# A change to a kernel

A Trainium2 kernel in raw Bass. Each change is traced through the code before it is run; then its result is given, and at the end why.

## The inputs

From the reference program:

~~~python
D_MODEL = 1024
BATCH = 1
SEQ = 256
DEPTH = 2
EPS = 1e-6
HEAD_DIM = 64
ATT_HEADS = 4
ATT_WIDTH = ATT_HEADS * HEAD_DIM
DILATED_PATTERNS = ((128, 1), (512, 4), (2048, 16))
ATT_BLOCK = 128
REL_BUCKETS = 32
REL_MAX_DISTANCE = 2048
GLA_HEADS = 4
GLA_DK = 64
GLA_DV = 128
GLA_RANK = 16
GLA_TAU = 16.0
GLA_CHUNK = 64
CONV_CH = 256
CONV_WIDTH = 3
MIX_WIDTH = ATT_WIDTH + GLA_HEADS * GLA_DV + CONV_CH
SPLIT_SIZES = (ATT_WIDTH, ATT_WIDTH, ATT_WIDTH,
               GLA_HEADS * GLA_DK, GLA_HEADS * GLA_DK,
               GLA_HEADS * GLA_DV, GLA_HEADS * GLA_DV,
               GLA_RANK,
               CONV_CH, CONV_CH, CONV_CH)
IN_COLS = 3 * ATT_WIDTH + 2 * GLA_HEADS * GLA_DK + 2 * GLA_HEADS * GLA_DV + GLA_RANK + 3 * CONV_CH
FFN_DENSE = 2816
N_EXPERTS = 8
TOP_K = 2
FFN_EXPERT = 3584
N_DENSE = (DEPTH + 1) // 2
N_MOE = DEPTH // 2
kernel_name = "hybrid_dilated_gla_shortconv_moe"
_drawn_inputs = setup_inputs
def setup_inputs(seed: int = 0) -> dict:
    key = jax.random.key(seed)
    ks = jax.random.split(key, 20)
    f32 = jnp.float32
    def nrm(k, shape, fan_in):
        return jax.random.normal(k, shape, f32) * fan_in ** -0.5
    def gain(k, shape):
        return 1.0 + 0.02 * jax.random.normal(k, shape, f32)
    return {
        "x": jax.random.normal(ks[0], (BATCH, SEQ, D_MODEL), f32),
        "w_mix_in": nrm(ks[1], (DEPTH, D_MODEL, IN_COLS), D_MODEL),
        "w_mix_out": nrm(ks[2], (DEPTH, MIX_WIDTH, D_MODEL), MIX_WIDTH),
        "g_mix": gain(ks[3], (DEPTH, D_MODEL)),
        "rel_bias": 0.2 * jax.random.normal(ks[4], (REL_BUCKETS, ATT_HEADS), f32),
        "gla_w_gate": nrm(ks[5], (DEPTH, GLA_RANK, GLA_HEADS * GLA_DK), GLA_RANK),
        "gla_b_gate": 0.1 * jax.random.normal(ks[6], (DEPTH, GLA_HEADS * GLA_DK), f32),
        "gla_g_norm": gain(ks[7], (DEPTH, GLA_DV)),
        "conv_w": nrm(ks[8], (DEPTH, CONV_WIDTH, CONV_CH), CONV_WIDTH),
        "g_ffn": gain(ks[9], (DEPTH, D_MODEL)),
        "ffn_w1": nrm(ks[10], (N_DENSE, D_MODEL, FFN_DENSE), D_MODEL),
        "ffn_w3": nrm(ks[11], (N_DENSE, D_MODEL, FFN_DENSE), D_MODEL),
        "ffn_w2": nrm(ks[12], (N_DENSE, FFN_DENSE, D_MODEL), FFN_DENSE),
        "moe_router": nrm(ks[13], (N_MOE, D_MODEL, N_EXPERTS), D_MODEL),
        "moe_w1": nrm(ks[14], (N_MOE, N_EXPERTS, D_MODEL, FFN_EXPERT), D_MODEL),
        "moe_w3": nrm(ks[15], (N_MOE, N_EXPERTS, D_MODEL, FFN_EXPERT), D_MODEL),
        "moe_w2": nrm(ks[16], (N_MOE, N_EXPERTS, FFN_EXPERT, D_MODEL), FFN_EXPERT),
        "g_final": gain(ks[17], (D_MODEL,)),
    }
def setup_inputs(seed=0):
    import zlib
    import numpy as np
    out = dict(_drawn_inputs(seed))
    spreads = {}
    factors = {}
    for name, (base, spread) in spreads.items():
        noise = np.random.default_rng([zlib.crc32(name.encode()), seed]).standard_normal(out[name].shape)
        drawn = base * np.exp(spread * noise) if base else spread * noise
        out[name] = __import__('jax').numpy.asarray(drawn.astype(out[name].dtype))
    for name, factor in factors.items():
        out[name] = (out[name] * factor).astype(out[name].dtype)
    return out
~~~

## The kernel

This version passes the check below. Parts that the changes do not touch are left out, as marked.

~~~python
from contextlib import ExitStack
import numpy as np
import concourse.bass as bass
from concourse import mybir
F32 = mybir.dt.float32
F32R = mybir.dt.float32r
I32 = mybir.dt.int32
U8 = mybir.dt.uint8
ALU = mybir.AluOpType
ACT = mybir.ActivationFunctionType
AX = mybir.AxisListType.X
ds = bass.ds
P = 128
D = 1024
SEQ = 256
NT = SEQ // P
KD = D // P
# ... lines 18 to 24 left out
EXPERTS = 8
F_DENSE = 2816
F_EXPERT = 3584
FC = 512
BLOCK = 2048
LEVELS = 7
GROUPS = 3
# ... lines 32 to 34 left out
SWEEPS = -(-(SEQ - 32 * LIGHT) // CAP) + 1
# ... lines 36 to 61 left out
BASE = [0, N_MIX + N_DENSE_BLOCKS]
DENSE0 = N_MIX
MOE0 = BASE[1] + N_MIX
SLOTS = 6
RAW_FIXED = 3
# ... lines 67 to 73 stand in the diff
        return MIX_IN[m][1] * MIX_IN[m][3]
    return BLOCK
def raw_plan():
    slot, use, before, count, last = {}, {}, {}, [0] * SLOTS, [None] * SLOTS
# ... lines 78 to 84 left out
def shape_constants():
    c = np.zeros((P, K_COLS), np.float32)
    c[:, K_ID:K_ID + P] = np.eye(P)
    s, t = np.meshgrid(np.arange(P), np.arange(P), indexing="ij")
    masks = np.zeros((P, LEVELS * P), np.int32)
    for level in range(LEVELS):
        half = 1 << level
        mid = t // (2 * half) * (2 * half) + half
        between = np.where(t >= mid, (s >= mid) & (s <= t), (s > t) & (s < mid))
        c[:, K_LEV + level * P:K_LEV + (level + 1) * P] = between
        masks[:, level * P:(level + 1) * P] = (s // (2 * half) == t // (2 * half)) & (s < mid) & (t >= mid)
    c[:, K_LEV + 7 * P:K_LEV + 8 * P] = s > t
    c[:, K_LEV + 8 * P:K_LEV + 9 * P] = s <= t
# ... lines 98 to 103 stand in the diff
    d = np.maximum(dist, 0)
    ratio = np.log(np.maximum(d, 1).astype(np.float32) / exact) / np.float32(np.log(REL_MAX_DISTANCE / exact))
    large = np.minimum(exact + (ratio * (REL_BUCKETS - exact)).astype(np.int32), REL_BUCKETS - 1)
    onehot[np.where(d < exact, d, large), np.arange(512)] = 1.0
    held = sum(((dist >= 0) & (dist % dil == 0) & (dist // dil <= win // dil)).astype(np.int32)
               for win, dil in DILATED_PATTERNS)
    onehot[REL_BUCKETS] = np.where(held > 0, np.log(np.maximum(held, 1)), FAR)
    return c, masks, onehot
def trunk(nc, x_in, w_mix_in, w_mix_out, g_mix, rel_bias, gla_w_gate, gla_b_gate, gla_g_norm, conv_w,
          g_ffn, ffn_w1, ffn_w3, ffn_w2, moe_router, moe_w2, g_final, moe_up,
          g_cols_in, consts_in, masks_in, onehot_in, out):
    raw_slot, raw_use, raw_before = raw_plan()
    ctx = ExitStack()
    with ctx:
        at = [(nc.sbuf_base + 31) // 32 * 32]
        def place(name, cols, dt=F32, offset=None):
            size = 1 if dt == U8 else 4
            where = at[0] if offset is None else offset
            t = nc.alloc_sbuf_tensor_at(name, [P, cols], dt, offset=where)
            if offset is None:
                at[0] += (cols * size + 31) // 32 * 32
            return t
# ... lines 126 to 132 left out
            wlo.append(place(f"wlo{i}", BLOCK, F32R))
        x = place("x", NT * D)
        h_at = at[0]
# ... lines 136 to 142 stand in the diff
        masks = place("masks", LEVELS * P, U8)
        small = place("small", 224)
        router_at = at[0]
        router = place("router", 16 * KD, F32R)
# ... lines 147 to 152 left out
        f_lo = place("f_lo", KD * SEQ, F32R)
# ... lines 154 to 180 left out
        setup_sums = place("setup_sums", 9 * P, offset=base["qT"])
# ... lines 182 to 191 left out
        at[0] = ffn_arena
# ... lines 193 to 198 left out
        at[0] = ffn_arena
# ... lines 200 to 202 left out
        gate = [place(f"gate{i}", GROUPS * 256) for i in range(2)]
# ... lines 204 to 211 left out
        ones_r = place("ones_r", P, F32R, offset=masks_at)
# ... lines 213 to 226 left out
        logit = small[:, 88:104]
# ... lines 228 to 230 left out
        chosen = nc.alloc_sbuf_tensor_at("chosen", [P, 16], F32R, offset=router_at + 256)
        router_parts = router[:].rearrange("p (k i e) -> p k i e", k=KD, i=2)
        router_whole = setup_router[:].rearrange("p (k e) -> p k e", k=KD)
        small2 = nc.alloc_sbuf_tensor_at("small2", [P, 64], F32, offset=max(mix_end, dense_end, moe_end))
        assert max(mix_end, dense_end, moe_end) + 64 * 4 + 512 + 64 + 32 <= nc.sbuf_usable_end
        gates, place1, most = small2[:, 0:16], small2[:, 16:32], small2[:, 48:49]
# ... lines 237 to 240 left out
        limit = small[:, 32:40]
        ones = nc.alloc_sbuf_tensor_at("ones", [P, P], F32, offset=max(mix_end, dense_end, moe_end) + 320)
        psum = ctx.enter_context(nc.psum_tensor("psum", [P, 8 * 512], F32))
# ... lines 244 to 249 stand in the diff
        hi_ready, lo_ready, block_used = sem("hi_ready"), sem("lo_ready"), sem("block_used")
        raw_first, hi_first, lo_first = sem("raw_first"), sem("hi_first"), sem("lo_first")
        bias_spread, out_half = sem("bias_spread"), sem("out_half")
        warm_set, g_ps = sem("warm_set"), sem("g_ps")
        x_loaded = [sem(f"x_loaded{t}") for t in range(NT)]
        consts_loaded, tables_loaded, params_loaded = sem("consts_loaded"), sem("tables_loaded"), sem("params_loaded")
        hot_loaded, first_gains, gains_loaded = sem("hot_loaded"), sem("first_gains"), sem("gains_loaded")
        gate_loaded = sem("gate_loaded")
        bias_ps, bias_sb, bias_stored, bias_loaded = (sem(n) for n in ("bias_ps", "bias_sb", "bias_stored", "bias_loaded"))
        ones_set, power_set, router_split = sem("ones_set"), sem("power_set"), sem("router_split")
        router_scaled = sem("router_scaled")
        masks_set, c_ps, c_sb, sums_set = sem("masks_set"), sem("c_ps"), sem("c_sb"), sem("sums_set")
        x_ready, squares, means, roots, h_ready = (sem(n) for n in ("x_ready", "squares", "means", "roots", "h_ready"))
        hT_ps, hT_hi, hT_ready = sem("hT_ps"), sem("hT_hi"), sem("hT_ready")
        q_ps, glr_ps, gq_ps, z_ps = (sem(n) for n in ("q_ps", "glr_ps", "gq_ps", "z_ps"))
        qk_sb, glr_sb, cin_sb, gqk_sb, av_sb, ln_sb = (sem(n) for n in ("qk_sb", "glr_sb", "cin_sb", "gqk_sb", "av_sb", "ln_sb"))
        log_ready, log_cast, log_split = sem("log_ready"), sem("log_cast"), sem("log_split")
        e_ps, decay_sb, level_sb, s_ps, s_sb = (sem(n) for n in ("e_ps", "decay_sb", "level_sb", "s_ps", "s_sb"))
        att_ps, logits_sb, top_sb, exp_sb, prob_ready = (sem(n) for n in ("att_ps", "logits_sb", "top_sb", "exp_sb", "prob_ready"))
        pT_ps, pT_sb, atto_ps = sem("pT_ps"), sem("pT_sb"), sem("atto_ps")
        gv_ps, gv_sb, gr_ps, gr_sb, gr_silu = (sem(n) for n in ("gv_ps", "gv_sb", "gr_ps", "gr_sb", "gr_silu"))
        conv_sb, o_ps, sq8_sb, ms8_sb, rs8_sb, go_sb, go_ps, out_ps = (
            sem(n) for n in ("conv_sb", "o_ps", "sq8_sb", "ms8_sb", "rs8_sb", "go_sb", "go_ps", "out_ps"))
# ... lines 273 to 285 stand in the diff
        rel_set = sem("rel_set")
        act_step, dve_step = sem("act_step"), sem("dve_step")
        stored = sem("stored")
        def ident():
            return consts[:, K_ID:K_ID + P]
# ... lines 291 to 295 left out
        def quarter(f, j, t):
            return f[:, 4 * j * SEQ:4 * (j + 1) * SEQ].rearrange("p (k s) -> p k s", k=4)[:, :, t * P:(t + 1) * P]
# ... lines 298 to 300 left out
        def blocks_done(sweep, p, turn=0):
            return PER_EXPERT * turn + (RING + PER_SWEEP * sweep + 2 * 4 + p + 1)
        def y_count(sweep, e, turn=0):
            return turn + ((EXPERTS + 1) * sweep + e)
        def groups(sweep, p):
            return LIGHT if p in LIGHT_PLACES and sweep == 0 else GROUPS
# ... lines 307 to 340 left out
        def _(sp):
            def fill(n, src, rows, cols, turn=0, per=0, uses=0):
                s = raw_slot[n]
                before = raw_before[n]
                dst = raw[s][:, 0:rows * cols].rearrange("p (k c) -> p k c", k=rows)
                until = None if before is None else sp.lower_val(per * turn + before + 1)
                load = sp.dma_start(dst, src)
                if until is not None:
                    load.wait_op(lo_ready, until, "sem-ge")
# ... lines 350 to 352 left out
            def mixer(l):
                b = BASE[l]
                w = ktiles(w_mix_in[l])
                for i, (c, nc_, k, nk) in enumerate(MIX_IN):
                    if l == 0 and i == 0:
                        sp.dma_start(raw[raw_slot[0]][:, 0:4 * nc_].rearrange("p (k c) -> p k c", k=4),
                                     w[:, 0:4, c:c + nc_]).then_inc(raw_first, 16)
                        sp.dma_start(raw[raw_slot[0]][:, 4 * nc_:8 * nc_].rearrange("p (k c) -> p k c", k=4),
# ... lines 361 to 367 stand in the diff
                for i, r in enumerate(OUT_ROWS):
                    fill(b + N_IN + i, ktiles(wo[r:r + 2 * P, :]), 2, D)
            def dense_chunk(c, turn):
                n = DENSE0 + 6 * c
                cols = ds(turn * FC + c * FC, FC)
                for i, w in enumerate((ffn_w1, ffn_w3)):
                    for k in range(2):
                        if c == 0 and i == 1 and k == 1:
                            sp.wait_ge(mix_ready, 4)
                        fill(n + 2 * i + k, ktiles(w[0])[:, 4 * k:4 * k + 4, cols], 4, FC, turn, 6)
                for k in range(2):
                    rows = ffn_w2[0][ds(turn * FC + (c * FC + 2 * P * k), 2 * P), :]
                    fill(n + 4 + k, ktiles(rows), 2, D, turn, 6)
            def free_pair(f):
                pair = f // 2
                if pair in (0, 1):
                    sp.wait_ge(lo_ready, MOE0 - 2 * (1 - pair))
                elif 2 <= pair < 5:
                    sp.wait_ge(block_used, MOE0 - SLOTS + 1 + (pair - 2))
                elif 5 <= pair < 5 + ARENA // 2:
                    sp.wait_ge(go_ps, 4)
                elif 5 + ARENA // 2 <= pair < 8 + ARENA // 2:
                    sp.wait_ge(block_used, MOE0 - SLOTS + 1 + (pair - 2 - ARENA // 2))
                elif pair == RING // 2 - 1:
                    sp.wait_ge(go_ps, 4)
                    sp.wait_ge(logit_ps, 1)
                return ring[ring_slot(f)], f + 2
            def load_up(f, who, turn, j, some=None):
                nk = 1 if j < STEPS - 1 else 2
                for b in (some or range(KD // nk))[::2]:
                    to, until = free_pair(f + b)
                    src = moe_up[ds(who, 1), (8 * j + b) // 2]
                    sp.dma_start(to[:, :], src.rearrange("e p c -> p (e c)")
                                 ).wait_op(moe_used, until, "sem-ge").then_inc(moe_full[ring_slot(f + b)], 16)
            def load_down(f, who, turn, j):
                w = moe_w2[0].rearrange("e (n p k) d -> n p e k d", p=P, k=4)
                for b in range(0, QUARTER[j] // 64, 2):
                    to, until = free_pair(f + b)
                    src = w[2 * j + b // 2, :, ds(who, 1)].rearrange("p e k d -> p (e k d)")
                    sp.dma_start(to[:, :], src
                                 ).wait_op(moe_used, until, "sem-ge").then_inc(moe_full[ring_slot(f + b)], 16)
            def expert(sweep, e, who, turn=0, last=False):
# ... lines 410 to 419 left out
                if sweep == 0 and isinstance(turn, int):
                    sp.wait_ge(count_sb, 1)
# ... lines 422 to 433 left out
            sp.dma_start(g_row[0:1, :], g_mix[0:1, :]).then_inc(first_gains, 16)
            for t in range(NT):
                sp.dma_start(x[:, t * D:(t + 1) * D], x_in[0, t * P:(t + 1) * P, :]).then_inc(x_loaded[t], 16)
            sp.dma_start(consts[:, 0:P], consts_in[:, 0:P]).then_inc(consts_loaded, 16)
# ... lines 438 to 449 left out
            sp.wait_ge(count_sb, 1)
            count = sp.value_load(most_int[0:1, 0:1], min_val=0, max_val=SEQ)
            with sp.If(count > CAP):
                for sweep in range(1, SWEEPS):
                    sweep_experts(sweep)
                sp.wait_ge(h_ready, 12)
            for t in range(NT):
                sp.wait_ge(h_ready, 8 + t + 1)
                sp.dma_start(out[0, t * P:(t + 1) * P, :], h[:, t * D:(t + 1) * D]).then_inc(stored, 16)
            sp.wait_ge(stored, 16 * NT)
        @block.gpsimd
        def _(pool):
# ... lines 462 to 481 left out
            pool.dma_start(setup_masks[:], masks_in).then_inc(params_loaded, 16)
            pool.dma_start(conv_k, conv_w).then_inc(params_loaded, 16)
            pool.dma_start(gnorm, gla_g_norm).then_inc(params_loaded, 16)
# ... lines 485 to 490 stand in the diff
            pool.dma_start(bias_once, setup_bias[0:NH, :]).then_inc(bias_stored, 16)
            pool.wait_ge(bias_stored, 16)
            pool.dma_start(bias_dram, bass.AP(tensor=bias_once.tensor, offset=bias_once.offset, ap=[[0, P], [1, NH * 512]])
# ... lines 494 to 519 left out
            pool.wait_ge(count_sb, 1)
            count = pool.value_load(most_int[0:1, 0:1], min_val=0, max_val=SEQ)
# ... lines 522 to 526 left out
        def _(act):
            def split(n, turn=0, per=0):
# ... lines 529 to 534 left out
                nc.scalar.copy(whi[w][:, 0:size], raw[s][:, 0:size]).then_inc(hi_ready, 1)
# ... lines 536 to 542 left out
            def turn_hi(i, t):
                for j in range(2):
                    act.wait_ge(hT_ps, 4 * i + 2 * t + j + 1)
                    nc.scalar.copy(quarter(f_hi, j, t), four(bank[2 * t + j])).then_inc(hT_hi, 1)
            step = [0]
            def link(ins):
                step[0] += 1
                ins.then_inc(act_step, 1)
                act.wait_ge(act_step, step[0])
            def mixer(l):
                b = BASE[l]
                act.wait_ge(gr_ps, l + 1)
                nc.scalar.copy(gr[:, 0:512], bank[4][:]).then_inc(gr_sb, 1)
                act.wait_ge(block_used, b + 1)
                nc.scalar.copy(av[:], bank[5][:]).then_inc(av_sb, 1)
                split(b + 6)
                act.wait_ge(block_used, b + 3)
                nc.scalar.copy(gr[:, 512:1024], bank[6][:]).then_inc(gr_sb, 1)
# ... lines 561 to 564 left out
                nc.scalar.copy(glr[0:RANK, :], bank[2][0:RANK, 0:256]).then_inc(glr_sb, 1)
                act.wait_ge(block_used, b + 5)
                nc.scalar.copy(cin[:], bank[3][:]).then_inc(cin_sb, 1)
# ... lines 568 to 571 left out
                nc.scalar.copy(qT[:], bank[0][:]).then_inc(qk_sb, 1)
                act.wait_ge(block_used, b + 7)
                nc.scalar.copy(kT[:], bank[1][:]).then_inc(qk_sb, 1)
# ... lines 575 to 581 left out
                nc.scalar.copy(log_hi[:], log_a[:]).then_inc(log_cast, 1)
                act.wait_ge(gv_ps, l + 1)
                nc.scalar.copy(gv[:, 0:512], bank[5][:]).then_inc(gv_sb, 1)
# ... lines 585 to 593 left out
                nc.scalar.copy(gv[:, 512:1024], bank[6][:]).then_inc(gv_sb, 1)
# ... lines 595 to 608 left out
                nc.scalar.copy(gkT[:], bank[5][:]).then_inc(gqk_sb, 1)
                for j in range(3):
                    act.wait_ge(pT_ps, 3 * l + j + 1)
                    nc.scalar.copy(pT[:, 512 * j:512 * (j + 1)], bank[j][:]).then_inc(pT_sb, 1)
# ... lines 613 to 622 left out
                nc.scalar.copy(f_hi[:, 0:512], bank[0][:]).then_inc(mix_hi, 1)
                act.wait_ge(conv_sb, l + 1)
                nc.scalar.copy(f_hi[:, 512:1024], cy[:]).then_inc(mix_hi, 1)
# ... lines 626 to 639 left out
                    act.wait_ge(go_ps, 2 * l + j + 1)
                    nc.scalar.activation(f_hi[:, 1024 + 512 * j:1536 + 512 * j], bank[4 + j][:], ACT.Copy,
                                         scale=gnorm[:, l:l + 1]).then_inc(mix_hi, 1)
                if l == 0:
# ... lines 644 to 649 stand in the diff
                turn_hi(2 * l + 1, 1)
                if l:
                    act.wait_ge(hT_ready, 14)
# ... lines 653 to 656 left out
            def d_gT(c, t, turn=0, width=FC):
                act.wait_ge(gT_ps, 2 * turn + 2 * c + t + 1)
                nc.scalar.copy(gT_hi[t][:, 0:width], bank[2 * t][:, 0:width]).then_inc(gT_h, 1)
# ... lines 660 to 692 left out
            def gathered(sweep, p):
                v = gathering(sweep, p)
                act.wait_ge(xe_ps, 2 * v + 1)
                if p in (-1, EXPERTS - 2):
                    nc.scalar.copy(xe[0][:, 0:4 * CAP], bank[3 if p < 0 else 0][:, 0:4 * CAP]).then_inc(xe_act, 1)
                    return
                for i in range(2):
                    to = xe[i][:, 0:4 * CAP].rearrange("p (b k c) -> p b k c", b=2, k=2)
                    ins = nc.scalar.copy(to, two_rows(0, 2, i))
                ins.then_inc(xe_act, 1)
            def expert(sweep, e, turn=0, last=False):
                for j, p in enumerate((-1, 7, 19, 27)):
                    silu(sweep, j, p, e, turn, groups(sweep, e))
                if last:
                    n = groups(sweep, e) - 1
                    act.wait_ge(down_end, sweep + 1)
                    nc.scalar.copy(y_hi[:, 0:256 * n], bank[6][:, 0:256 * n]).then_inc(y_sb, 1)
                    act.wait_ge(moe_used, blocks_done(sweep, PER_EXPERT * e + 33))
                    nc.scalar.copy(y_hi[:, 256 * n:256 * (n + 1)], bank[7][:, 0:256]).then_inc(y_sb, 1)
# ... lines 712 to 716 left out
                nc.scalar.copy(rows_of(y_hi, n), down_rows(n)).then_inc(y_sb, 1)
# ... lines 718 to 725 left out
            nc.scalar.copy(whi[0][:, 0:1024], raw[raw_slot[0]][:, 0:1024]).then_inc(hi_first, 1)
            turn_hi(0, 0)
            act.wait_ge(raw_full[raw_slot[0]], 16)
            nc.scalar.copy(whi[0][:, 1024:2048], raw[raw_slot[0]][:, 1024:2048]).then_inc(hi_ready, 1)
            turn_hi(0, 1)
            act.wait_ge(bias_ps, 1)
            nc.scalar.copy(setup_bias[0:NH, :], bank[4][0:NH, :]).then_inc(bias_sb, 1)
# ... lines 733 to 737 left out
            nc.scalar.copy(router_parts[:, :, 0, :], router_whole).then_inc(router_split, 1)
# ... lines 739 to 746 left out
            act.wait_ge(logit_ps, 1)
            for t in range(NT):
                act.wait_ge(roots, 6 + t + 1)
                act.wait_ge(h_ready, 6 + t + 1)
                nc.scalar.activation(xn[:, t * D:(t + 1) * D], h[:, t * D:(t + 1) * D], ACT.Copy,
                                     scale=rs[:, t:t + 1]).then_inc(xn_ready, 1)
            act.wait_ge(gdiff_sb, 1)
            nc.scalar.activation(gexp, gdiff, ACT.Exp).then_inc(gexp_sb, 1)
# ... lines 755 to 757 left out
            act.wait_ge(count_sb, 1)
# ... lines 759 to 765 left out
        def _(dve):
            step = [0]
            def link(ins):
                step[0] += 1
                ins.then_inc(dve_step, 1)
                dve.wait_ge(dve_step, step[0])
            def split(n, turn=0, per=0):
# ... lines 773 to 775 left out
                nc.vector.tensor_tensor(wlo[w][:, 0:size], raw[s][:, 0:size], whi[w][:, 0:size].bitcast(F32),
                                        ALU.subtract).then_inc(lo_ready, 1)
            def rest(dst, src, hi, sem_in, value, sem_out):
                dve.wait_ge(sem_in, value)
                nc.vector.tensor_tensor(dst, src, hi.bitcast(F32), ALU.subtract).then_inc(sem_out, 1)
# ... lines 781 to 810 left out
            def mixer(l):
# ... lines 812 to 878 left out
                dve.wait_ge(tables_loaded, 32)
# ... lines 880 to 921 left out
                nc.vector.tensor_scalar(ms8, sq8, 1.0 / DV, EPS, ALU.mult, ALU.add).then_inc(ms8_sb, 1)
# ... lines 923 to 931 left out
                for j in range(2):
                    dve.wait_ge(mix_hi, 4 * l + 3 + j)
                    o = 1024 + 512 * j
                    nc.vector.scalar_tensor_tensor(f_lo[:, o:o + 512], bank[4 + j][:], gnorm[:, l:l + 1],
                                                   f_hi[:, o:o + 512].bitcast(F32), ALU.mult,
                                                   ALU.subtract).then_inc(mix_ready, 1)
# ... lines 938 to 970 left out
            def dense_chunk(c, turn=0):
# ... lines 972 to 983 left out
                else:
# ... lines 985 to 988 left out
                    for t in range(NT):
                        dve.wait_ge(y_ps, c + 1) if t == 0 else dve.wait_ge(block_used, BASE[1])
                        for j in range(2):
                            o = D * t + 512 * j
                            ins = nc.vector.tensor_tensor(x[:, o:o + 512], x[:, o:o + 512], bank[4 + 2 * t + j][:],
                                                          ALU.add)
# ... lines 995 to 1005 left out
            def pick_rows(*experts):
                for i, who in enumerate(experts):
                    for t in range(NT):
                        a = CAP * (2 * t + i)
                        ins = nc.vector.tensor_scalar(pick[:, a:a + CAP], consts[:, K_IOTA:K_IOTA + CAP],
                                                      place1[:, ds(who + EXPERTS * t, 1)], None, ALU.is_equal)
                ins.then_inc(pick_sb, 1)
            def gathered(sweep, p):
                v = gathering(sweep, p)
                if p in (-1, EXPERTS - 2):
                    dve.wait_ge(xe_ps, 2 * v + 2)
                    nc.vector.tensor_copy(xe[0][:, 4 * CAP:8 * CAP], bank[4 if p < 0 else 1][:, 0:4 * CAP]
                                          ).then_inc(xe_dve, 1)
                    return
                dve.wait_ge(xe_ps, 2 * v + 2)
                for i in range(2):
                    to = xe[i][:, 4 * CAP:8 * CAP].rearrange("p (b k c) -> p b k c", b=2, k=2)
# ... lines 1023 to 1043 stand in the diff
                link(nc.vector.tensor_scalar(place1, place1, -1.0, None, ALU.add))
                pick_rows(0)
                link(nc.vector.tensor_tensor(hot2, chosen[:].bitcast(F32), hot1, ALU.subtract))
                link(nc.vector.tensor_tensor(by_sign, hot2, hot1, ALU.subtract))
                link(nc.vector.tensor_tensor(by_sign, by_sign, logit, ALU.mult))
# ... lines 1049 to 1058 stand in the diff
                link(nc.vector.tensor_tensor(g2, gexp, g1, ALU.mult))
                for t in range(NT):
                    o = EXPERTS * t
                    link(nc.vector.tensor_scalar(hot2[:, o:o + EXPERTS], hot2[:, o:o + EXPERTS], g2[:, t:t + 1], None,
                                                 ALU.mult))
                for t in range(NT):
                    o = EXPERTS * t
                    link(nc.vector.scalar_tensor_tensor(gates[:, o:o + EXPERTS], hot1[:, o:o + EXPERTS], g1[:, t:t + 1],
                                                        hot2[:, o:o + EXPERTS], ALU.mult, ALU.add))
                order_experts()
                nc.vector.memset(small2[:, 54:55], 0.0).then_inc(added, 1)
            def order_experts():
                n = EXPERTS - 1
                dve.wait_ge(counts_sb, 1)
                link(nc.vector.scalar_tensor_tensor(load, counts, float(EXPERTS), consts[:, K_DOWN:K_DOWN + EXPERTS],
                                                    ALU.mult, ALU.add))
                other = load[:, 1:EXPERTS].rearrange("p (a b) -> p a b", a=1).broadcast_to([P, n, n])
                own = load[:, 1:EXPERTS].rearrange("p (a b) -> p a b", b=1).broadcast_to([P, n, n])
                pairs = versus.rearrange("p (a b) -> p a b", a=n)
                link(nc.vector.tensor_tensor(pairs, other, own, ALU.is_gt))
                link(nc.vector.tensor_reduce(rank[:, 1:EXPERTS], pairs, AX, ALU.add))
                place_ = consts[:, K_IOTA:K_IOTA + n].rearrange("p (a b) -> p a b", b=1).broadcast_to([P, n, n])
                ranks = rank[:, 1:EXPERTS].rearrange("p (a b) -> p a b", a=1).broadcast_to([P, n, n])
                number = consts[:, K_IOTA + 1:K_IOTA + EXPERTS].rearrange("p (a b) -> p a b", a=1)
                link(nc.vector.tensor_tensor(pairs, ranks, place_, ALU.is_equal))
                link(nc.vector.tensor_tensor(pairs, pairs, number.broadcast_to([P, n, n]), ALU.mult))
                link(nc.vector.memset(load, 0.0))
                link(nc.vector.tensor_reduce(load[:, 1:EXPERTS], pairs, AX, ALU.add))
                for to, of, some in ((0, 0, 1), (1, 4, 1), (2, 1, 1), (3, 5, 1), (4, 2, 1), (5, 6, 1), (6, 3, 1), (7, 7, 1)):
                    nc.vector.tensor_copy(order[:, to:to + some], load[:, of:of + some])
                link(nc.vector.memset(rank[:, 0:1], 0.0))
                link(nc.vector.tensor_scalar(limit, rank, float(n - len(LIGHT_PLACES)), -32.0 * (GROUPS - LIGHT), ALU.is_ge, ALU.mult))
# ... lines 1091 to 1093 left out
                nc.vector.tensor_scalar(most_int[:, 0:1], most, float(CAP), None, ALU.add).then_inc(count_sb, 1)
# ... lines 1095 to 1118 left out
            def expert(sweep, e, turn=0, last=False):
                v = turn + (EXPERTS * sweep + e)
                if isinstance(turn, int):
                    dve.wait_ge(count_sb, 1)
# ... lines 1123 to 1169 left out
            nc.vector.memset(ones[:], 1.0).then_inc(ones_set, 1)
            dve.wait_ge(ones_set, 1)
            nc.vector.tensor_copy(warm[:].rearrange("p (n c) -> p n c", n=4),
                                  ones[:].rearrange("p (n c) -> p n c", n=1).broadcast_to([P, 4, P])).then_inc(warm_set, 1)
# ... lines 1174 to 1181 left out
            nc.vector.tensor_tensor(wlo[0][:, 0:1024], first[:, 0:1024], whi[0][:, 0:1024].bitcast(F32),
                                    ALU.subtract).then_inc(lo_first, 1)
            dve.wait_ge(hi_ready, 1)
            nc.vector.tensor_tensor(wlo[0][:, 1024:2048], first[:, 1024:2048], whi[0][:, 1024:2048].bitcast(F32),
                                    ALU.subtract).then_inc(lo_ready, 1)
# ... lines 1187 to 1196 left out
            nc.vector.tensor_tensor(router_parts[:, :, 1, :], router_whole, router_parts[:, :, 0, :].bitcast(F32),
                                    ALU.subtract).then_inc(router_split, 1)
            nc.vector.tensor_copy(masks[:], setup_masks[:]).then_inc(masks_set, 1)
            dve.wait_ge(tables_loaded, 32)
            nc.vector.tensor_copy(sums[:], setup_sums[:]).then_inc(sums_set, 1)
# ... lines 1202 to 1215 left out
            dve.wait_ge(count_sb, 1)
# ... lines 1217 to 1226 left out
        def _(pe):
            mm = nc.tensor.matmul
# ... lines 1229 to 1235 left out
            def rows(k, t):
                o = k * SEQ + t * P
                return f_hi[:, o:o + P], f_lo[:, o:o + P]
# ... lines 1239 to 1260 left out
            def by_token_parts(n, nk, cols, t, bk, at_, i):
                o = bank[bk][:, at_:at_ + cols]
                pe.wait_ge(lo_ready, n + 1)
                for k in range(nk):
                    if k % 4 == 0:
                        pe.wait_ge(hT_hi, 4 * i + 2 * t + k // 4 + 1)
# ... lines 1267 to 1269 left out
                pe.wait_ge(hT_ready, 4 * i + 2 * t + 2)
# ... lines 1271 to 1286 left out
            def keep_warm(n):
                for _ in range(n):
                    mm(bank[6][:], sums[:, 4 * P:5 * P], sums[:, 5 * P:9 * P], start=True, stop=True)
# ... lines 1290 to 1302 left out
            def first_values():
                def part(t, ks, f, w, first=False, last=False):
# ... lines 1305 to 1311 left out
                pe.wait_ge(hT_hi, 1)
# ... lines 1313 to 1316 left out
                pe.wait_ge(hT_hi, 3)
# ... lines 1318 to 1321 left out
                for t in range(NT):
                    pe.wait_ge(hT_hi, 2 * t + 2)
                    part(t, range(4, KD), f_hi, whi[0])
                    part(t, range(4, KD), f_hi, wlo[0])
                for t in range(NT):
                    pe.wait_ge(hT_ready, 2 * t + 2)
# ... lines 1328 to 1574 left out
            def dense_chunk(c, turn=0):
                if c == 0:
                    pe.wait_ge(hT_ready, 6)
# ... lines 1578 to 1583 left out
                if c == 0:
                    pe.wait_ge(hT_ready, 8)
# ... lines 1586 to 1619 left out
            def turn_places(v, bk):
                pe.wait_ge(diag_sb, v + 1)
                mm(bank[bk][:, 0:SEQ], ones_r[:], diag[:], start=True, stop=True).then_inc(rows_ps, 1)
# ... lines 1623 to 1735 left out
                    e_up(0, f + 34, turn, rows_at(e + 1), range(6, 8), then)
            def sweep_experts(sweep):
                gather(gathering(sweep, -1), 3)
# ... lines 1739 to 1744 stand in the diff
                for e in range(EXPERTS - 1):
                    expert(sweep, e)
                expert(sweep, EXPERTS - 1, last=True)
# ... lines 1748 to 1755 left out
            with pe.Fori(0, DENSE_FULL - 3) as c:
                dense_chunk(2, c)
            dense_chunk(DENSE_FULL - 1)
# ... lines 1759 to 1793 stand in the diff
            count = pe.value_load(most_int[0:1, 0:1], min_val=0, max_val=SEQ)
            with pe.If(count > CAP):
                for sweep in range(1, SWEEPS):
                    sweep_experts(sweep)
_OUT_SHAPE = (1, SEQ, D)
def kernel(x, w_mix_in, w_mix_out, g_mix, rel_bias, gla_w_gate, gla_b_gate, gla_g_norm, conv_w, g_ffn,
# ... lines 1800 to 1806 left out
    taps = np.asarray(conv_w).reshape(DEPTH, 3, 2, P).transpose(3, 0, 2, 1).reshape(P, DEPTH * 6)
    given.update(conv_w=taps, gla_g_norm=np.asarray(gla_g_norm).T)
    cut = 4 * sum(QUARTER[:-1])
    w13 = np.stack([np.asarray(given.pop("moe_w1"))[0], np.asarray(given.pop("moe_w3"))[0]])
    whole = w13[..., :cut].reshape(2, EXPERTS, KD // 2, 2, P, STEPS - 1, cut // (STEPS - 1))
    whole = whole.transpose(1, 5, 2, 4, 3, 0, 6).reshape(EXPERTS, -1, P, 2 * BLOCK)
    end = w13[..., cut:].reshape(2, EXPERTS, KD // 4, 2, 2, P, F_EXPERT - cut)
    end = end.transpose(1, 2, 5, 3, 0, 4, 6).reshape(EXPERTS, -1, P, 2 * BLOCK)
    given.update(moe_up=np.concatenate([whole, end], axis=1))
    given.update(g_cols=np.asarray(g_ffn)[1].reshape(KD, P).T)
# ... lines 1817 to 1820 left out
    for name, a in given.items():
        a = np.ascontiguousarray(a)
# ... lines 1823 to 1828 left out
~~~

## The check

Each version is built for the chip and then run in the instruction-level simulator with its race detector on. The run must end, and the outputs must be finite and agree with the reference within bounds. A version can fail by a data race, a semaphore race, a deadlock, NaN or inf, wrong values, a read of memory that it has not written, or a refusal by the build. The simulator fills memory that was never written with NaN and refuses most reads of bytes that still belong to an earlier tile. The race detector takes semaphore waits and drains, with what follows from them, as order. Queue order serves between TensorE's matmuls and transposes, except in the row-tile case below; on another engine it does not order a compute instruction's write after an earlier compute instruction's read, whatever the distance. It also counts as data races, when nothing orders them, two engines on one PSUM bank and 32-partition quadrant, reads included; two matmuls from different row tiles of one tiling mode into one bank and quadrant; and two Pool instructions in which different Q7 cores both read or both write the same 16 partitions, the cores being counted from each operand's start partition. A wait on an engine's compute instruction covers its earlier compute instructions. Most reads of SBUF or PSUM bytes last written under another tensor's name are refused, padding included.

## Change 1, to the kernel above

~~~diff
--- before.py
+++ after.py
@@ -67,7 +67,10 @@
 K_ID, K_IOTA, K_DOWN = 0, P, 2 * P
 K_SLOT = K_DOWN + 16
 K_LEV = K_SLOT + GROUPS + 1
-K_COLS = K_LEV + 9 * P
+K_FOLD = K_LEV + 9 * P
+PAIRS = EXPERTS * EXPERTS
+FOLD = PAIRS + EXPERTS
+K_COLS = K_FOLD + FOLD
 def block_size(n):
     m = n - BASE[1] if n >= BASE[1] else n
     if m < N_IN:
@@ -98,6 +101,9 @@
     c[:, K_IOTA:K_IOTA + P] = np.arange(P)
     c[:, K_DOWN:K_DOWN + 16] = np.tile(np.arange(EXPERTS, 0, -1), 2)
     c[:, K_SLOT:K_SLOT + GROUPS] = 32 * np.arange(GROUPS) + (np.arange(P) % 32)[:, None]
+    same = (np.arange(P)[:, None] % EXPERTS == np.arange(EXPERTS)).astype(np.float32)
+    c[:, K_FOLD:K_FOLD + PAIRS] = (same[:, None, :] - same[:, :, None]).reshape(P, PAIRS)
+    c[:, K_FOLD + PAIRS:] = same
     onehot = np.zeros((REL_BUCKETS + 1, 512), np.float32)
     dist = 255 - np.arange(512)
     exact = REL_BUCKETS // 2
@@ -136,7 +142,7 @@
         h = place("h", NT * D)
         f_at = at[0]
         f_hi = place("f_hi", KD * SEQ, F32R)
-        consts = place("consts", K_COLS - 9 * P)
+        consts = place("consts", K_LEV)
         sums_at = at[0]
         sums = place("sums", 9 * P, F32R)
         masks_at = at[0]
@@ -244,6 +250,9 @@
         bank = [psum[:, 512 * i:512 * (i + 1)] for i in range(8)]
         bias_dram = nc.dram_tensor("bias_by_distance", [P, NH * 512], F32).ap()
         bias_once = nc.dram_tensor("bias_once", [NH, 512], F32).ap()
+        fold_of = gate[1][0:2 * EXPERTS, PAIRS:PAIRS + FOLD]
+        def logit_cols_of(t):
+            return gate[1][0:2 * EXPERTS, 2 * P * (t + 1):2 * P * (t + 1) + P]
         def sem(name):
             return ctx.enter_context(nc.semaphore(name))
         raw_full = [sem(f"raw_full{i}") for i in range(SLOTS)]
@@ -273,13 +282,14 @@
         mix_hi, mix_ready = sem("mix_hi"), sem("mix_ready")
         h1_ps, h3_ps, silu_sb, g_ready, gT_ps, gT_h, gT_ready, y_ps = (
             sem(n) for n in ("h1_ps", "h3_ps", "silu_sb", "g_ready", "gT_ps", "gT_h", "gT_ready", "y_ps"))
-        logit_ps, gdiff_sb, gexp_sb, chosen_sb, place_ps, place_sb, count_sb, xn_ready = (
-            sem(n) for n in ("logit_ps", "gdiff_sb", "gexp_sb", "chosen_sb", "place_ps", "place_sb", "count_sb", "xn_ready"))
+        logit_rows, logit_cols, logit_ps, gdiff_sb, gexp_sb, chosen_sb, place_ps, place_sb, count_sb, xn_ready = (
+            sem(n) for n in ("logit_rows", "logit_cols", "logit_ps", "gdiff_sb", "gexp_sb", "chosen_sb", "place_ps", "place_sb", "count_sb", "xn_ready"))
         moe_full = [sem(f"moe_full{i}") for i in range(RING // 2)]
         moe_used, e_silu, e_g, e_gT = (sem(n) for n in ("moe_used", "e_silu", "e_g", "e_gT"))
         pick_sb, xe_ps, xe_act, xe_dve, pickT_sb = (
             sem(n) for n in ("pick_sb", "xe_ps", "xe_act", "xe_dve", "pickT_sb"))
         diag_sb, rows_ps = sem("diag_sb"), sem("rows_ps")
+        fold_loaded = sem("fold_loaded")
         counts_ps, counts_sb = sem("counts_ps"), sem("counts_sb")
         down_end, last_back = sem("down_end"), sem("last_back")
         y_sb, y_split, back_ps, added = (sem(n) for n in ("y_sb", "y_split", "back_ps", "added"))
@@ -361,7 +371,7 @@
                                      w[:, 4:8, c:c + nc_]).then_inc(raw_full[raw_slot[0]], 16)
                         continue
                     if l == 0 and i == 3:
-                        sp.dma_start(setup_sums[:], consts_in[:, K_LEV:]).then_inc(tables_loaded, 16)
+                        sp.dma_start(setup_sums[:], consts_in[:, K_LEV:K_FOLD]).then_inc(tables_loaded, 16)
                         sp.dma_start(consts[:, P:], consts_in[:, P:K_LEV]).then_inc(tables_loaded, 16)
                     fill(b + i, w[:, k:k + nk, c:c + nc_], nk, nc_)
                 wo = w_mix_out[l]
@@ -485,6 +495,7 @@
             pool.dma_start(setup_router[:].rearrange("p (k e) -> p k e", k=KD),
                            moe_router[0].rearrange("(k p) e -> p k e", p=P)).then_inc(params_loaded, 16)
             pool.dma_start(g_cols, g_cols_in).then_inc(params_loaded, 16)
+            pool.dma_start(fold_of[:], consts_in[0:2 * EXPERTS, K_FOLD:]).then_inc(fold_loaded, 16)
             pool.wait_ge(ones_set, 3)
             gate_weights(0)
             pool.wait_ge(bias_sb, 1)
@@ -644,6 +655,9 @@
                     split(b + 19)
                 norm_squares(2 * l + 1, 0)
                 turn_hi(2 * l + 1, 0)
+                if l:
+                    act.wait_ge(logit_rows, 1)
+                    nc.scalar.copy(logit_cols_of(0), bank[4][0:2 * EXPERTS, 0:P]).then_inc(logit_cols, 1)
                 if l == 0:
                     norm_squares(2 * l + 1, 1)
                     split(b + 20)
@@ -1023,21 +1037,18 @@
                     ins = nc.vector.tensor_copy(to, two_rows(2, 2, i))
                 ins.then_inc(xe_dve, 1)
             def route():
+                dve.wait_ge(logit_rows, 2)
+                nc.vector.tensor_copy(logit_cols_of(1), bank[5][0:2 * EXPERTS, 0:P]).then_inc(logit_cols, 1)
                 dve.wait_ge(logit_ps, 1)
-                parts = bank[4][:, 0:64].rearrange("p (t i e) -> p t e i", t=NT, i=4)[:, :, :, 0:2]
-                logits_ = logit.rearrange("p (t e) -> p t e", t=NT)
-                link(nc.vector.tensor_reduce(logits_, parts, AX, ALU.add))
-                every = [P, NT, EXPERTS, EXPERTS]
-                versus_ = gate[0][:, 0:NT * EXPERTS * EXPERTS].rearrange("p (t a b) -> p t a b", t=NT, a=EXPERTS)
-                other = logit.rearrange("p (t a b) -> p t a b", t=NT, a=1).broadcast_to(every)
-                own = logit.rearrange("p (t a b) -> p t a b", t=NT, b=1).broadcast_to(every)
-                link(nc.vector.tensor_tensor(versus_, other, own, ALU.subtract))
-                flat = gate[0][:, 0:NT * EXPERTS * EXPERTS].rearrange("p (t c) -> p t c", t=NT)
-                least = gate[1][:, 0:EXPERTS * EXPERTS].rearrange("p (t c) -> p t c", t=1)
-                link(nc.vector.tensor_tensor(flat, flat, least.broadcast_to([P, NT, EXPERTS * EXPERTS]), ALU.is_gt))
+                fresh = bank[4][:, SEQ:SEQ + NT * FOLD].rearrange("p (t c) -> p t c", t=NT)
+                flat = gate[0][:, 0:NT * PAIRS].rearrange("p (t c) -> p t c", t=NT)
+                versus_ = gate[0][:, 0:NT * PAIRS].rearrange("p (t a b) -> p t a b", t=NT, a=EXPERTS)
+                least = gate[1][:, 0:PAIRS].rearrange("p (t c) -> p t c", t=1)
+                link(nc.vector.tensor_tensor(flat, fresh[:, :, 0:PAIRS], least.broadcast_to([P, NT, PAIRS]), ALU.is_gt))
                 link(nc.vector.tensor_reduce(place_of.rearrange("p (t e) -> p t e", t=NT), versus_, AX, ALU.add))
                 nc.vector.tensor_scalar(chosen[:], place_of, 1.5, None, ALU.is_lt).then_inc(chosen_sb, 1)
                 link(nc.vector.tensor_scalar(hot1, place_of, 0.5, None, ALU.is_lt))
+                nc.vector.tensor_copy(logit.rearrange("p (t e) -> p t e", t=NT), fresh[:, :, PAIRS:])
                 dve.wait_ge(place_ps, 1)
                 dve.wait_ge(chosen_sb, 1)
                 link(nc.vector.tensor_tensor(place1, chosen[:].bitcast(F32), bank[5][:, 0:16], ALU.mult))
@@ -1049,10 +1060,10 @@
                 link(nc.vector.tensor_reduce(gdiff, by_sign.rearrange("p (t e) -> p t e", t=NT), AX, ALU.add))
                 dve.wait_ge(roots, 8)
                 nc.vector.tensor_tensor(gdiff, gdiff, rs, ALU.mult).then_inc(gdiff_sb, 1)
+                nc.vector.tensor_copy(ones_r[:], ones[:])
+                gathered(0, -1)
                 dve.wait_ge(counts_ps, 1)
                 nc.vector.tensor_copy(counts, bank[7][:, 0:8]).then_inc(counts_sb, 1)
-                nc.vector.tensor_copy(ones_r[:], ones[:])
-                gathered(0, -1)
                 dve.wait_ge(gexp_sb, 1)
                 link(nc.vector.tensor_scalar(g1, gexp, 1.0, None, ALU.add))
                 link(nc.vector.reciprocal(g1, g1))
@@ -1739,6 +1750,11 @@
                 f = PER_SWEEP * sweep
                 pe.wait_ge(xe_act, gathering(sweep, -1) + 1)
                 e_up(0, f, 0, rows_at(0), range(0, 4))
+                if sweep == 0:
+                    for t in range(NT):
+                        ins = mm(bank[7][:, 0:8], ones[:], chosen[:, 8 * t:8 * t + 8].bitcast(F32), start=t == 0,
+                                 stop=t == NT - 1)
+                    ins.then_inc(counts_ps, 1)
                 pe.wait_ge(xe_dve, gathering(sweep, -1) + 1)
                 e_up(0, f, 0, rows_at(0), range(4, 8))
                 pe.wait_ge(counts_sb, 1)
@@ -1759,35 +1775,34 @@
             dense_chunk(DENSE_FULL)
             mixer(1)
             pe.wait_ge(router_split, 2)
-            def logits_hi(t):
-                for k in range(KD):
-                    if k % 4 == 0:
-                        pe.wait_ge(hT_hi, 12 + 2 * t + k // 4 + 1)
-                    mm(bank[4][:, 32 * t:32 * t + 16], rows(k, t)[0], router[:, 16 * k:16 * k + 16],
-                       start=k == 0, stop=False)
-            def logits_lo(t):
-                for k in range(KD):
-                    if k % 4 == 0:
-                        pe.wait_ge(hT_ready, 12 + 2 * t + k // 4 + 1)
-                    ins = mm(bank[4][:, 32 * t:32 * t + 8], rows(k, t)[1], router[:, 16 * k:16 * k + 8],
-                             start=False, stop=k == KD - 1)
+            def logits(t, parts):
+                for part in parts:
+                    for k in range(KD):
+                        if k % 4 == 0:
+                            pe.wait_ge((hT_hi, hT_ready)[part], 12 + 2 * t + k // 4 + 1)
+                        ins = mm(bank[4 + t][0:2 * EXPERTS, 0:P], router[:, 16 * k:16 * k + 16], rows(k, t)[part],
+                                 start=part == 0 and k == 0, stop=part == 1 and k == KD - 1)
                 return ins
-            logits_hi(0)
-            logits_lo(0)
+            def fold_logits(t):
+                pe.wait_ge(logit_cols, t + 1)
+                return mm(bank[4][:, SEQ + FOLD * t:SEQ + FOLD * (t + 1)], logit_cols_of(t), fold_of, start=True, stop=True)
+            pe.wait_ge(fold_loaded, 16)
+            logits(0, (0, 1)).then_inc(logit_rows, 1)
+            keep_warm(2)
             turn_rows(3, 1)
-            keep_warm(3)
-            logits_hi(1)
-            logits_lo(1).then_inc(logit_ps, 1)
-            keep_warm(4)
+            fold_logits(0)
+            keep_warm(2)
+            logits(1, (0,))
+            logits(1, (1,)).then_inc(logit_rows, 1)
+            keep_warm(1)
+            fold_logits(1).then_inc(logit_ps, 1)
+            keep_warm(6)
             pe.wait_ge(chosen_sb, 1)
             after, until = sums[:, LEVELS * P:(LEVELS + 1) * P], sums[:, (LEVELS + 1) * P:(LEVELS + 2) * P]
             mm(bank[5][:, 0:16], until, chosen[:], start=True, stop=False)
             mm(bank[5][:, 8:16], until, chosen[:, 0:8], start=False, stop=False)
             mm(bank[5][:, 8:16], after, chosen[:, 0:8], start=False, stop=True).then_inc(place_ps, 1)
-            for t in range(NT):
-                ins = mm(bank[7][:, 0:8], ones[:], chosen[:, 8 * t:8 * t + 8].bitcast(F32), start=t == 0, stop=t == NT - 1)
-            ins.then_inc(counts_ps, 1)
-            keep_warm(2)
+            keep_warm(4)
             pe.wait_ge(xn_ready, 2)
             sweep_experts(0)
             pe.wait_ge(count_sb, 1)
~~~

### Trace

Step 1. The hunks in order.
- Constants: `K_FOLD`, `PAIRS` = 64, `FOLD` = 72. `K_COLS` grows by 72.
- `shape_constants`: columns `K_FOLD:` hold pair differences (64), then a fold matrix (8).
- `consts = place("consts", K_LEV)`: the size expression.
- `fold_of` = `gate[1]` rows 0:16, columns 64:136. `logit_cols_of(t)` = rows 0:16, columns 256:384 and 512:640.
- Semaphores `logit_rows`, `logit_cols`, `fold_loaded`.
- The `setup_sums` load is cut at `K_FOLD`.
- Pool: one more DMA, into `fold_of`.
- ACT: one PSUM copy from bank 4 between the two `turn_hi` calls of layer 1.
- DVE `route`: a copy out of bank 5, pair differences read from bank 4, `logit` copied later, the counts copy moved behind `gathered(0, -1)`.
- PE: counts matmuls moved into `sweep_experts`; logits computed transposed in banks 4 and 5, then folded into bank 4 columns 256:400; `keep_warm` calls redistributed.

Step 2. Sizes. Previously `K_COLS - 9 * P` equalled `K_LEV`, so `consts` keeps its size. `consts_in[:, K_LEV:K_FOLD]` is 9*128 columns, equal to `setup_sums`. `consts_in[0:16, K_FOLD:]` is 16 by 72, equal to `fold_of`. `gate[1]` has 3*256 = 768 columns and the last new column is 639. The ranges 0:64 (`least`), 64:136, 256:384 and 512:640 are disjoint. No SBUF is added.

Step 3. Does the algebra match? `router_parts` is `(k i e)`, so `router[:, 16*k:16*k+16]` is 8 high columns, then 8 low ones. With it as stationary operand and `rows(k, t)[part]` as moving operand, the output is [16, 128]: rows 0:8 the high part, rows 8:16 the low part. `same[r, e]` is 1 where r % 8 == e, so folding sums both halves. Pair (a, b) has weight `same[r, b] - same[r, a]`, hence logit_b - logit_a. The removed code subtracted `own` (varying with a) from `other` (varying with b), the same value. The diagonal has weight zero, giving exact zero. The extra low-by-low product only adds precision. The fold is a plain fp32 matmul, so no rounding to F32R enters. The values agree.

Step 4. Matmul legality. Logits: K = 128, M = 16, N = 128, output at partition 0. Fold: K = 16, M = 128, N = 72, both operands F32 at partition 0. Bank 4 use ends at 256 + 144 = 400, under 512. The two folds lie on the same row position, so they are not different row tiles of one mode.

Step 5. Do the written bits break a sum? `logits(0)` starts once at part 0, k 0, and stops at part 1, k 7. Nothing else starts in bank 4 until `fold_logits(0)`. The PSUM page of the Trainium skill says a first matmul clears bits, not data, over its bank and quadrants. `fold_logits(1)` therefore leaves columns 256:328 intact. `logits(1)` accumulates in bank 5 while bank 4 is separate, and `keep_warm` is in bank 6.

Step 6. The handshake. PE: `logits(0)` waits hT_hi 13 and 14, hT_ready 13 and 14, and sets logit_rows = 1. ACT has already issued `turn_hi(3, 0)`, which gives hT_hi 14, before `act.wait_ge(logit_rows, 1)`, so no cycle arises. ACT copies and sets logit_cols = 1. PE runs `turn_rows(3, 1)`, then `fold_logits(0)` waits for 1. ACT runs `turn_hi(3, 1)`; `logits(1)` waits hT_hi 16 and hT_ready 16, and sets logit_rows = 2. DVE copies, logit_cols = 2, `fold_logits(1)`, logit_ps = 1. It closes.

Step 7. Can DVE's increment meet PE's wait for 1? DVE needs logit_rows 2, issued by PE after that wait has passed. Only ACT's increment can meet it. No semaphore race.

Step 8. PSUM sharing. ACT reads bank 4 while PE writes bank 6 and turns rows; by `turn_hi`, t = 1 uses banks 2 and 3. The fold into bank 4 waits for the copy. DVE reads bank 5 while PE touches bank 6. The place matmul into bank 5 waits `chosen_sb`, which follows that DVE copy. DVE reads bank 4 after logit_ps; PE's next writes are to bank 6, then bank 5.

Step 9. The late copy `logit <- fresh[:, :, PAIRS:]` reads bank 4 after `chosen_sb`. `gathered` shows bank 4 taken by gather -1. That gather needs `pick`, set by `pick_rows(0)` with `pick_sb` after this copy on DVE, and the linked `place1` waits cover the copy. The wait inside `gather` is left out, but `pick` is its operand. `by_sign * logit` follows several links, so the read of `logit` is ordered.

Step 10. Moved counts. Could bank 7 belong to `e_up` of step 0, which is half accumulated when the counts matmul starts there? In the old code both halves of `e_up` preceded `pe.wait_ge(counts_sb, 1)` while DVE might still be reading bank 7. A use of bank 7 there would have been a race, so those halves lie elsewhere. The counts are issued before the `counts_sb` wait, and DVE reaches `counts_ps` after `gathered(0, -1)`, whose xe_ps comes from the earlier gather. `gexp` on ACT needs only `gdiff_sb`, which comes before.

Step 11. Can the counts hang on weights? `e_up(..., range(0, 4))` needs expert 0's first loads. SP has `sp.wait_ge(count_sb, 1)` inside `expert`, after left-out lines, and count_sb now depends on that `e_up`. Whether the first loads precede it is not printed. Expert 0 is fixed first by `pick_rows(0)`, so its loads need no order, and nothing printed puts them behind the wait.

Step 12. `chosen` overlays `router` at byte 256. It is written after logit_ps, so after every router read. It is now read later, by the counts; the DVE writes moved before the counts wait go to `ones_r` at `masks_at` and to `xe`. Neither is the counts' operand: those are `ones` and `chosen`.

Step 13. `keep_warm(2)` now stands before `turn_rows(3, 1)`. If bank 6 held layer 1's output for t = 1, its addition into `x` must be done first. PE has hT_ready 14 by then, a DVE increment. Whether DVE adds t = 1 before that subtraction is in left-out lines, so this is a possible, unproved conflict.

Step 14. `fold_of` is written at setup in `gate[1]`, whose arena is reset from `at[0] = ffn_arena`. If mixer or dense buffers cover those bytes, the data would be lost. The placements are left out. `pe.wait_ge(fold_loaded, 16)` orders the DMA itself, and ACT's write of columns 256:384 likewise rests on the same placement. No printed line shows an overlap.

Step 15. Weighing. Algebra, sizes, handshakes, banks and moved counts all close on printed lines. What remains is the unseen life of `gate[1]` (a read under another name) and the bank 6 warm-up. The riskiest new access is PE's read of `fold_of`, closed as far as printed by `pe.wait_ge(fold_loaded, 16)`. The forecast is that the version will pass.

Verdict before the run: it passes the check (chance of passing: 68 in 100).

### Result

The version passed the check. It also gave the right result on a Trainium2 chip.

## Why change 1 passed

A near version was refused by the build:

~~~text
AssertionError: tensor_tensor: in0 and in1 cannot both be in PSUM; an instruction reads at most one non-scalar input from PSUM (copy one to SBUF first)
  line 1838, in kernel: trunk(nc, *args)
  line 772, in trunk: @block.vector
  line 1220, in _: route()
  line 1041, in route: link(nc.vector.tensor_tensor(versus_, other, own, ALU.subtract))
~~~

From that version to this one (the hunks that bear on the fault; 5 others are left out):

~~~diff
--- before.py
+++ after.py
@@ -100,5 +102,7 @@
     c[:, K_DOWN:K_DOWN + 16] = np.tile(np.arange(EXPERTS, 0, -1), 2)
     c[:, K_SLOT:K_SLOT + GROUPS] = 32 * np.arange(GROUPS) + (np.arange(P) % 32)[:, None]
-    c[:, K_FOLD:K_FOLD + EXPERTS] = np.arange(P)[:, None] % EXPERTS == np.arange(EXPERTS)
+    same = (np.arange(P)[:, None] % EXPERTS == np.arange(EXPERTS)).astype(np.float32)
+    c[:, K_FOLD:K_FOLD + PAIRS] = (same[:, None, :] - same[:, :, None]).reshape(P, PAIRS)
+    c[:, K_FOLD + PAIRS:] = same
     onehot = np.zeros((REL_BUCKETS + 1, 512), np.float32)
     dist = 255 - np.arange(512)
@@ -247,4 +251,5 @@
         bias_dram = nc.dram_tensor("bias_by_distance", [P, NH * 512], F32).ap()
         bias_once = nc.dram_tensor("bias_once", [NH, 512], F32).ap()
+        fold_of = gate[1][0:2 * EXPERTS, PAIRS:PAIRS + FOLD]
         def logit_cols_of(t):
             return gate[1][0:2 * EXPERTS, 2 * P * (t + 1):2 * P * (t + 1) + P]
@@ -1034,17 +1041,13 @@
                 nc.vector.tensor_copy(logit_cols_of(1), bank[5][0:2 * EXPERTS, 0:P]).then_inc(logit_cols, 1)
                 dve.wait_ge(logit_ps, 1)
-                fresh = bank[4][:, SEQ:SEQ + NT * EXPERTS]
-                every = [P, NT, EXPERTS, EXPERTS]
-                versus_ = gate[0][:, 0:NT * EXPERTS * EXPERTS].rearrange("p (t a b) -> p t a b", t=NT, a=EXPERTS)
-                other = fresh.rearrange("p (t a b) -> p t a b", t=NT, a=1).broadcast_to(every)
-                own = fresh.rearrange("p (t a b) -> p t a b", t=NT, b=1).broadcast_to(every)
-                link(nc.vector.tensor_tensor(versus_, other, own, ALU.subtract))
-                flat = gate[0][:, 0:NT * EXPERTS * EXPERTS].rearrange("p (t c) -> p t c", t=NT)
-                least = gate[1][:, 0:EXPERTS * EXPERTS].rearrange("p (t c) -> p t c", t=1)
-                link(nc.vector.tensor_tensor(flat, flat, least.broadcast_to([P, NT, EXPERTS * EXPERTS]), ALU.is_gt))
+                fresh = bank[4][:, SEQ:SEQ + NT * FOLD].rearrange("p (t c) -> p t c", t=NT)
+                flat = gate[0][:, 0:NT * PAIRS].rearrange("p (t c) -> p t c", t=NT)
+                versus_ = gate[0][:, 0:NT * PAIRS].rearrange("p (t a b) -> p t a b", t=NT, a=EXPERTS)
+                least = gate[1][:, 0:PAIRS].rearrange("p (t c) -> p t c", t=1)
+                link(nc.vector.tensor_tensor(flat, fresh[:, :, 0:PAIRS], least.broadcast_to([P, NT, PAIRS]), ALU.is_gt))
                 link(nc.vector.tensor_reduce(place_of.rearrange("p (t e) -> p t e", t=NT), versus_, AX, ALU.add))
                 nc.vector.tensor_scalar(chosen[:], place_of, 1.5, None, ALU.is_lt).then_inc(chosen_sb, 1)
                 link(nc.vector.tensor_scalar(hot1, place_of, 0.5, None, ALU.is_lt))
-                nc.vector.tensor_copy(logit, fresh)
+                nc.vector.tensor_copy(logit.rearrange("p (t e) -> p t e", t=NT), fresh[:, :, PAIRS:])
                 dve.wait_ge(place_ps, 1)
                 dve.wait_ge(chosen_sb, 1)
@@ -1783,6 +1786,6 @@
             def fold_logits(t):
                 pe.wait_ge(logit_cols, t + 1)
-                return mm(bank[4][:, SEQ + EXPERTS * t:SEQ + EXPERTS * (t + 1)], logit_cols_of(t),
-                          consts[0:2 * EXPERTS, K_FOLD:K_FOLD + EXPERTS], start=True, stop=True)
+                return mm(bank[4][:, SEQ + FOLD * t:SEQ + FOLD * (t + 1)], logit_cols_of(t), fold_of, start=True, stop=True)
+            pe.wait_ge(fold_loaded, 16)
             logits(0, (0, 1)).then_inc(logit_rows, 1)
             keep_warm(2)
~~~

The easiest place to break was the pair difference in `route`. Once the logits stand in bank 4, the natural line subtracts one broadcast view of them from another, and both are VectorE tensor inputs in PSUM. The near version did that: `other` and `own` were both views of `fresh = bank[4][:, SEQ:SEQ + NT * EXPERTS]`, and the build refused `link(nc.vector.tensor_tensor(versus_, other, own, ALU.subtract))` by name.

The deciding rule is in the message: at most one non-scalar input from PSUM. The Trainium skill's PSUM page gives the same limit and adds that a second such input reads as zeros with no error on trn2.

The passing version lets TensorE subtract. `(same[:, None, :] - same[:, :, None])` puts the 64 pair weights into `fold_of`, so `fold_logits` writes finished differences, with 8 plain logits after them, into columns 256:328 and 328:400. The compare then has one PSUM input, `fresh[:, :, 0:PAIRS]`; its other input, `least`, is in `gate[1]`, which is SBUF. The kernel before the change was legal because `logit`, in `small`, had been reduced out of PSUM first.

The handshake `logit_rows`, `logit_cols`, `logit_ps` orders each copy and fold.

The trace in hindsight. The forecast was right, but the legality that mattered most was never tested: step 4 covers the matmuls and no step counts the PSUM inputs of the new `tensor_tensor`. Steps 3, 6 and 7, on algebra and handshake, carry most of the forecast.

Step 10 is false in "both halves of `e_up` preceded `pe.wait_ge(counts_sb, 1)` while DVE might still be reading bank 7". The old counts copy stood before `gathered(0, -1)`, and PE waits `xe_dve` before `range(4, 8)`, so only the first half could overlap that read. Its conclusion still holds by that half.

Steps 9, 11, 13 and 14 rested partly on left-out lines. The pass shows no hang, bank 6 race or foreign read of `fold_of` in the simulator.

To carry over. When a change makes a VectorE instruction read PSUM directly instead of an SBUF copy, count the tensor inputs of each such instruction that lie in PSUM, views of one tensor included: at most one is allowed.
